# A change to a kernel

A Trainium2 kernel in Tile. Each change is traced through the code before it is run; then its result is given, and at the end why.

## The inputs

From the reference program:

~~~python
D_MODEL = 1024
BATCH = 1
SEQ = 256
DEPTH = 2
HEAD_DIM = 64
ATTN_WIDTH = D_MODEL // 2
ATTN_HEADS = ATTN_WIDTH // HEAD_DIM
KV_HEADS = 2
GROUP = ATTN_HEADS // KV_HEADS
IDX_HEADS = 16
IDX_DIM = 64
INDEX_TOPK = 256
Q_BLOCK = 128
CONV_WIDTH = D_MODEL // 4
CONV_KERNEL = 31
POOL_WIDTH = D_MODEL // 4
POOL_GROUPS = 4
POOL_GROUP_DIM = POOL_WIDTH // POOL_GROUPS
POOL_WINDOWS = (2, 4, 8, 16)
POOL_PAD = max(POOL_WINDOWS)
MIX_WIDTH = ATTN_WIDTH + CONV_WIDTH + POOL_WIDTH
D_FF = 4 * D_MODEL
PLE_DIM = 256
ROPE_THETA = 500000.0
ROPE_DIM = HEAD_DIM // 4
MAX_POS_OFFSET = 1024
NORM_EPS = 1e-6
LN_EPS = 1e-5
IN_SIZES = (
    ATTN_WIDTH,
    KV_HEADS * HEAD_DIM,
    KV_HEADS * HEAD_DIM,
    IDX_HEADS * IDX_DIM,
    IDX_DIM,
    IDX_HEADS,
    2 * CONV_WIDTH,
    POOL_WIDTH,
)
IN_WIDTH = int(sum(IN_SIZES))
IN_SPLITS = [int(v) for v in np.cumsum(IN_SIZES)[:-1]]
CHUNK = 64
EPS = 1e-6
LRU_WIDTH = D_MODEL
LRU_BLOCKS = 16
LRU_CONV = 4
LRU_C = 8.0
def setup_inputs(seed=0):
    out = dict(first_inputs(seed))
    for name, value in second_inputs(seed + 1).items():
        if name != "x":
            out[name + "_2"] = value
    return out
def setup_inputs(seed=0):
    import zlib
    import numpy as np
    out = dict(_drawn_inputs(seed))
    spreads = {}
    factors = {'conv_ln_b': 3.102,
     'ffn1_pre_g_2': 5.729,
     'ffn1_post_g_2': 8.0,
     'mix_pre_g_2': 2.745,
     'lru_conv_b_2': 5.661,
     'lru_b_a_2': 64.0,
     'lru_b_x_2': 64.0,
     'mix_post_g_2': 5.007,
     'ffn2_pre_g_2': 7.332,
     'ffn2_post_g_2': 26.484}
    for name, (base, spread) in spreads.items():
        noise = np.random.default_rng([zlib.crc32(name.encode()), seed]).standard_normal(out[name].shape)
        drawn = base * np.exp(spread * noise) if base else spread * noise
        out[name] = __import__('jax').numpy.asarray(drawn.astype(out[name].dtype))
    for name, factor in factors.items():
        out[name] = (out[name] * factor).astype(out[name].dtype)
    return out
~~~

## The kernel

This version passes the check below. Parts that the changes do not touch are left out, as marked.

~~~python
from contextlib import ExitStack
import numpy as np
import concourse.bass as bass
import concourse.tile as tile
from concourse import mybir
from concourse.masks import make_identity
from concourse._compat import with_exitstack
F32 = mybir.dt.float32
F32R = mybir.dt.float32r
BF16 = mybir.dt.bfloat16
I32 = mybir.dt.int32
AF = mybir.ActivationFunctionType
ALU = mybir.AluOpType
AX = mybir.AxisListType
P = 128
D = 1024
SEQ = 256
KD = D // P
LAG = 4
SLOTS = 8
RAW = 4
MID = 20
SMALL = 6
MP = 3
POOL_TAPS = 24
NEG = -1.0e30
GONE = -3.0e38
EPS = 1e-6
LN_EPS = 1e-5
WINDOWS = (2, 4, 8, 16)
CONV_K = 31
HIST = CONV_K - 1
DFF2 = 2816
GELU_C = 0.7978845608028654
MIX = {"xa": 0, "ya": 1024, "q": 2048, "k": 3072, "v": 4096, "g": 6144,
       "sb": 8192, "sc": 9216, "sh": 10240, "ga": 11264, "gb": 12288, "gc": 13312}
class Net:
    def __init__(self, ctx, tc, io, out):
        self.tc, self.nc, self.io, self.out = tc, tc.nc, io, out
        pool = lambda name, bufs, **k: ctx.enter_context(tc.tile_pool(name=name, bufs=bufs, **k))
# ... lines 41 to 45 left out
        self.ps = pool("ps", 2, space=bass.MemoryType.PSUM)
        self.cache = {}
        self.pos = [0, 0]
        self.who = 0
        self.last = [None, None]
        self.shared = {}
    def tile(self, shape, tag, dtype=F32, bufs=2, pool=None):
        return (pool or self.wk).tile(shape, dtype, tag=tag, name=tag, bufs=bufs)
    def mid(self, *shape):
        n = int(np.prod(shape))
        o = self.wk.tile([P, 528], F32, tag="mid", name="mid", bufs=MID)[:, :n]
        return o if len(shape) == 1 else self.shaped(o, shape)
    def small(self, *shape):
        n = int(np.prod(shape))
        o = self.wk.tile([P, 320], F32, tag="small", name="small", bufs=SMALL)[:, :n]
        return o if len(shape) == 1 else self.shaped(o, shape)
    @staticmethod
    def shaped(o, shape):
        names = "abcd"[:len(shape)]
        return o.rearrange("p (%s) -> p %s" % (" ".join(names), " ".join(names)), **dict(zip(names, shape)))
    def bank(self, tag):
        return self.ps.tile([P, 512], F32, tag=tag, name=tag, bufs={"mm": 2, "tr": 2, "acc": 4}[tag])
    def weights(self, t, load):
        i = self.pos[t]
        self.pos[t] += 1
        if t == 1:
            return self.cache.pop(i)
        nc = self.nc
        raw = self.raw_p.tile([P, 2, 512], F32, tag="raw", name="raw", bufs=RAW)
        hi = self.w_p.tile([P, 2, 512], F32R, tag="whi", name="whi", bufs=SLOTS)
        lo = self.w_p.tile([P, 2, 512], F32R, tag="wlo", name="wlo", bufs=SLOTS)
        width = load(raw)
        src = raw[:, :, :width]
        nc.scalar.activation(hi[:, :, :width], src, AF.Copy)
        nc.vector.tensor_sub(lo[:, :, :width], src, hi[:, :, :width].bitcast(F32))
        self.cache[i] = hi, lo
        return hi, lo
    def mm3(self, ps, lhs, k, rhs, j, width, start, stop):
        nc = self.nc
        xh, xl = lhs
        wh, wl = rhs
        o = ps[:, :width]
        nc.tensor.matmul(o, xh[:, k, :], wh[:, j, :width], start=start, stop=False)
        nc.tensor.matmul(o, xh[:, k, :], wl[:, j, :width], start=False, stop=False)
        self.last[self.who] = nc.tensor.matmul(o, xl[:, k, :], wh[:, j, :width], start=False, stop=stop)
    def cols(self, t, lhs, w, pieces, ps, ks=range(KD), first=True, last=True):
        ks = list(ks)
        width = sum(n for _, n in pieces)
        for c in range(0, len(ks), 2):
            k0 = ks[c]
            def load(raw):
                at = 0
                for c0, n in pieces:
                    src = w[k0 * P:(k0 + 2) * P, c0:c0 + n].rearrange("(k p) c -> p k c", p=P)
                    self.nc.sync.dma_start(raw[:, :, at:at + n], src)
                    at += n
                return width
            rhs = self.weights(t, load)
            for j in range(2):
                self.mm3(ps, lhs, k0 + j, rhs, j, width,
                         first and c + j == 0, last and c + j == len(ks) - 1)
            yield
    def rows(self, t, lhs, w, row0, nk, accs, first, last):
        for c in range(nk):
            def load(raw):
                self.nc.sync.dma_start(raw.rearrange("p h c -> p (h c)"),
                                       w[row0 + c * P:row0 + (c + 1) * P, :])
                return 512
            rhs = self.weights(t, load)
            for j in range(2):
                self.mm3(accs[j], lhs, c, rhs, j, 512, first and c == 0, last and c == nk - 1)
            yield
    def transpose(self, ps, j, src):
        self.nc.tensor.transpose(ps[:, j * P:(j + 1) * P], src, self.ident)
    def split(self, dst, k0, n, src):
        hi, lo = (d[:, k0:k0 + n, :] for d in dst)
        src = src.rearrange("p (k c) -> p k c", k=n)
        self.nc.scalar.activation(hi, src, AF.Copy)
        self.nc.vector.tensor_sub(lo, src, hi.bitcast(F32))
    def pair(self, n, tag, bufs):
        return (self.x_p.tile([P, n, P], F32R, tag=tag + "h", name=tag + "h", bufs=bufs),
                self.x_p.tile([P, n, P], F32R, tag=tag + "l", name=tag + "l", bufs=bufs))
    def turn(self, dst, k0, n, src):
        ps = self.bank("tr")
        for j in range(n):
            self.transpose(ps, j, src[:, j * P:(j + 1) * P])
        self.split(dst, k0, n, ps[:, :n * P])
    def turn_scaled(self, src, vec, c0):
        nc = self.nc
        dst = self.pair(KD, "x", 4)
        for half in range(2):
            ps = self.bank("tr")
            for j in range(4):
                self.transpose(ps, j, src[:, (4 * half + j) * P:(4 * half + j + 1) * P])
            for j in range(4):
                k = 4 * half + j
                s = ps[:, j * P:(j + 1) * P]
                g = vec[:, c0 + k:c0 + k + 1]
                self.last_act = nc.scalar.activation(dst[0][:, k, :], s, AF.Copy, scale=g)
                nc.vector.scalar_tensor_tensor(dst[1][:, k, :], s, g, dst[0][:, k, :].bitcast(F32),
                                               op0=ALU.mult, op1=ALU.subtract)
        return dst
    def rsqrt(self, sums, n, eps, half=False):
        g = self.nc.gpsimd
        m = sums[0].shape[-1]
        v = self.tile([P, 4], "rs_v", bufs=4)[:, :m]
        o = self.tile([P, 4], "rs_o", bufs=6)[:, :m]
        f = 4.0 if half else 1.0
        src = sums[0]
        if len(sums) == 2:
            g.tensor_add(v, sums[0], sums[1])
            src = v
        g.tensor_scalar(v, src, f / n, f * eps, op0=ALU.mult, op1=ALU.add)
        g.tensor_tensor(o, v, self.power[:, :m], op=ALU.pow)
        return o
    def sumsq(self, srcs):
        nc = self.nc
        ss = self.tile([P, 4], "ss", bufs=4)
        for j, src in enumerate(srcs):
            junk = self.tile([P, 1024], "junk", BF16, bufs=1)
            nc.scalar.activation(junk[:, :src.shape[-1]], src, AF.Square, accum_out=ss[:, j:j + 1])
        return [ss[:, j:j + 1] for j in range(len(srcs))]
    def scaled(self, src, f, tag):
        o = self.tile([P, 1], tag, bufs=4)
        self.nc.vector.tensor_scalar(o, src, f, None, op0=ALU.mult)
        return o
    def pre_norm(self, t, vec, c0):
        h = self.h[t]
        x = self.turn_scaled(h, vec, c0)
        with self.tc.issue_after(self.last_act.ins):
            ss = self.sumsq([h])
        return x, self.rsqrt(ss, D, EPS)
    def add_normed(self, t, accs, gain, half):
        nc, h = self.nc, self.h[t]
        r = self.rsqrt(self.sumsq(accs), D, EPS, half)
        tmp = [self.mid(512) for _ in range(2)]
        for j in range(2):
            nc.vector.tensor_mul(tmp[j], accs[j], gain[j])
        for j in range(2):
            c = slice(512 * j, 512 * j + 512)
            nc.vector.scalar_tensor_tensor(h[:, c], tmp[j], r, h[:, c], op0=ALU.mult, op1=ALU.add)
    def share(self, t, key, make):
        if t == 0:
            self.shared[key] = make()
        return self.shared[key]
    def gain(self, t, key, src):
        def make():
            halves = [self.mid(512) for _ in range(2)]
            for j, g in enumerate(halves):
                self.nc.sync.dma_start(g, src[512 * j:512 * j + 512].partition_broadcast(P))
            return halves
        return self.share(t, key, make)
    def setup(self):
        nc, io, cp = self.nc, self.io, self.cp
        self.h = [cp.tile([P, D], F32, tag="h%d" % t, name="h%d" % t) for t in range(2)]
        a = cp.tile([P, 86], F32, tag="v10", name="v1")
# ... lines 202 to 204 left out
        self.ident = cp.tile([P, P], F32, tag="ident", name="ident")
        make_identity(nc, self.ident)
        self.poolw = cp.tile([P, 2, P], F32, tag="poolw", name="poolw")
        nc.gpsimd.memset(self.poolw, 0.0)
        self.power = cp.tile([P, 4], F32, tag="power", name="power")
        nc.gpsimd.memset(self.power, -0.5)
        self.v1, self.v2 = [a], []
        for l in range(2):
            if l:
                a = cp.tile([P, 86], F32, tag="v11", name="v1")
                nc.scalar.dma_start(a, io["vec1"][1])
                self.v1.append(a)
            b = cp.tile([P, 112], F32, tag="v2%d" % l, name="v2")
            nc.scalar.dma_start(b, io["vec2"][l])
            self.v2.append(b)
    def setup_next(self):
        nc, io, cp = self.nc, self.io, self.cp
        self.rope1 = [self.rope_table(io["positions"][t], io["freq"][0:8], 8, "ra%d" % t) for t in range(2)]
        self.rope2 = [self.rope_table(io["positions_2"][t], io["freq"][8:136], P, "rb%d" % t) for t in range(2)]
        self.causal = cp.tile([P, SEQ], F32, tag="causal", name="causal")
# ... lines 225 to 227 left out
        self.cnt = cp.tile([P, 2, 16], F32, tag="cnt", name="cnt")
        nc.scalar.dma_start(self.cnt, io["pool_count"])
        self.decay = cp.tile([P, 4, 2, P], F32, tag="decay", name="decay")
        nc.scalar.dma_start(self.decay, io["decay"])
        self.hln = []
        for l in range(2):
            w = cp.tile([P, 4], F32, tag="hln%d" % l, name="hln")
            nc.vector.tensor_scalar(w, self.v1[l][:, 18:22], 0.5, None, op0=ALU.mult)
            self.hln.append(w)
    def setup_late(self):
        nc, cp = self.nc, self.cp
        self.lam = []
        for l in range(2):
            w = cp.tile([P, KD], F32, tag="lam%d" % l, name="lam")
# ... lines 242 to 247 left out
            nc.scalar.activation(e, e, AF.Exp)
            nc.vector.tensor_scalar(q, e, 1.0, None, op0=ALU.add)
            nc.scalar.activation(w, q, AF.Ln)
            d = self.small(KD)
            nc.vector.tensor_scalar(d, q, -1.0, None, op0=ALU.add)
            nc.vector.tensor_sub(d, e, d)
            nc.vector.reciprocal(q, q)
            nc.vector.tensor_mul(d, d, q)
            nc.vector.tensor_add(w, w, d)
            nc.vector.tensor_scalar(m, m, 0.0, None, op0=ALU.max)
            nc.vector.tensor_add(w, w, m)
            nc.vector.tensor_scalar(w, w, -2.0, None, op0=ALU.mult)
            self.lam.append(w)
        self.hb = []
        for l in range(2):
            w = cp.tile([P, 16], F32, tag="hb%d" % l, name="hb")
            nc.vector.tensor_scalar(w, self.v2[l][:, 64:80], 0.5, None, op0=ALU.mult)
            self.hb.append(w)
    def rope_table(self, pos, freq, n, tag):
        nc, cp = self.nc, self.cp
        pi_i = self.tile([P, 1], "rp_i", I32, bufs=2)
        nc.scalar.dma_start(pi_i, pos)
        pf = self.tile([P, 1], "rp_f", bufs=2)
# ... lines 271 to 273 left out
        nc.scalar.dma_start(a, freq.partition_broadcast(P))
        nc.vector.tensor_scalar(a, a, pf, None, op0=ALU.mult)
        nc.vector.tensor_scalar(k, a, float(1.0 / (2.0 * np.pi)), 12582912.0, op0=ALU.mult, op1=ALU.add)
        nc.vector.tensor_scalar(k, k, -12582912.0, None, op0=ALU.add)
        c1 = 6.28125
        c2 = float(np.float32(np.round((2.0 * np.pi - c1) * 2.0 ** 20) / 2.0 ** 20))
# ... lines 280 to 284 left out
        cos = cp.tile([P, 2, n], F32, tag=tag + "c", name=tag + "c")
        sin = cp.tile([P, 2, n], F32, tag=tag + "s", name=tag + "s")
        nc.scalar.activation(sin[:, 1, :], a, AF.Sin)
        nc.vector.tensor_scalar(sin[:, 0, :], sin[:, 1, :], -1.0, None, op0=ALU.mult)
        nc.vector.tensor_scalar(k, a, -1.0, None, op0=ALU.mult)
        nc.vector.tensor_tensor(a, a, k, op=ALU.max)
        nc.vector.tensor_scalar(a, a, -1.0, float(np.pi / 2), op0=ALU.mult, op1=ALU.add)
# ... lines 292 to 294 left out
    def turned(self, a, b, x, table, n):
        v = self.nc.vector
        cos, sin = table
        m = cos.shape[-1]
        v.tensor_mul(a, x, cos[:, None, :, :].to_broadcast([P, n, 2, m]))
        for i in range(2):
            v.tensor_mul(b[:, :, i, :], x[:, :, 1 - i, :], sin[:, None, i, :].to_broadcast([P, n, m]))
    def block1(self, t, l):
        nc, io = self.nc, self.io
        vec = self.v1[l]
        w_in = io["w_in"][l]
        kT = self.share(t, ("kT", l), lambda: self.tile([P, SEQ], "kT", bufs=1))
        kiT = self.share(t, ("kiT", l), lambda: self.tile([P, SEQ], "kiT", bufs=1))
        vv = self.share(t, ("v", l), lambda: self.tile([P, 2, P], "vv", bufs=1))
        mine = slice(t * P, (t + 1) * P)
        x, r = self.pre_norm(t, vec, 0)
        hr = self.scaled(r, 0.5, "hr")
        qT = self.mid(4, P)
        qiT = [self.mid(4, P) for _ in range(2)]
        y = self.pair(KD, "x", 4)
        self.local_start(t, l)
        ps = self.bank("mm")
        yield from self.cols(t, x, w_in, [(2384, 256)], ps)
        a = self.small(256)
        nc.scalar.activation(a, ps[:, :256], AF.Copy, scale=r)
        self.local_fill(t, self.pool_in, 16, a)
        ps = self.bank("mm")
        yield from self.cols(t, x, w_in, [(1872, 512)], ps)
        a = self.small(256)
        th = self.small(256)
        nc.scalar.activation(a, ps[:, :256], AF.Copy, scale=hr)
        nc.scalar.activation(th, ps[:, 256:], AF.Tanh, scale=hr)
        nc.vector.scalar_tensor_tensor(a, th, 1.0, a, op0=ALU.add, op1=ALU.mult)
        self.local_fill(t, self.conv_in, HIST, a)
        if t == 1:
            self.pool_all()
            self.conv_all(l)
        S = (t + 1) * P
        idx = self.small(SEQ)[:, :S]
        ps = self.bank("mm")
        yield from self.cols(t, x, w_in, [(1536, 336)], ps)
        u = self.mid(512)
        wi = self.tile([P, 16], "wi", bufs=2)
        nc.scalar.activation(u[:, :320], ps[:, :320], AF.Copy, scale=r)
        nc.scalar.activation(wi, ps[:, 320:336], AF.Copy, scale=r)
        self.rotate(t, u[:, 0:320], 5)
        nc.vector.tensor_copy(u[:, 384:448], u[:, 256:320])
        nc.vector.tensor_copy(u[:, 448:512], u[:, 256:320])
        tr = self.bank("tr")
        for j, c in enumerate((384, 0, 128)):
            self.transpose(tr, j, u[:, c:c + P])
        nc.vector.tensor_copy(kiT[:, mine], tr[:, :P])
        nc.scalar.copy(qiT[1][:, 2:4, :].rearrange("p a b -> p (a b)"), tr[:, P:3 * P])
        self.score_index(t, 3, wi, qiT, kiT, idx, True)
        ps = self.bank("mm")
        yield from self.cols(t, x, w_in, [(640, 128), (512, 128), (768, 256)], ps)
        u = self.mid(512)
        nc.scalar.activation(u[:, 128:], ps[:, 128:], AF.Copy, scale=r)
        nc.scalar.activation(vv[:, t, :], ps[:, :128], AF.Copy, scale=r)
        self.rotate(t, u[:, 128:512], 6)
        tr = self.bank("tr")
        for j, c in enumerate((256, 384, 128)):
            self.transpose(tr, j, u[:, c:c + P])
        nc.scalar.copy(qiT[0][:, 0:2, :].rearrange("p a b -> p (a b)"), tr[:, :2 * P])
        nc.vector.tensor_copy(kT[:, mine], tr[:, 2 * P:3 * P])
        self.score_index(t, 0, wi, qiT, kiT, idx, False)
        ps = self.bank("mm")
        yield from self.cols(t, x, w_in, [(1024, 512)], ps)
        u = self.mid(512)
        nc.scalar.activation(u, ps, AF.Copy, scale=r)
        self.rotate(t, u, 8)
        tr = self.bank("tr")
        for j in range(4):
            self.transpose(tr, j, u[:, j * P:(j + 1) * P])
        for b in range(2):
            nc.scalar.copy(qiT[b][:, 2 - 2 * b:4 - 2 * b, :].rearrange("p a b -> p (a b)"),
                           tr[:, 2 * b * P:2 * (b + 1) * P])
        self.score_index(t, 1, wi, qiT, kiT, idx, False)
        self.score_index(t, 2, wi, qiT, kiT, idx, False)
        self.select(t, idx)
        self.pool_finish(t, l, y)
        self.conv_finish(t, l, y)
        ps = self.bank("mm")
        yield from self.cols(t, x, w_in, [(0, 512)], ps)
        u = self.mid(512)
        nc.scalar.activation(u.rearrange("p (g k d) -> p k g d", g=4, k=2),
                             ps.rearrange("p (k g d) -> p k g d", g=4, k=2), AF.Copy, scale=r)
        self.rotate(t, u, 8)
        tr = self.bank("tr")
        for j in range(4):
            self.transpose(tr, j, u[:, j * P:(j + 1) * P])
        nc.scalar.copy(qT.rearrange("p a b -> p (a b)"), tr)
        self.attention(t, idx, qT, kT, vv, y)
        g = self.gain(t, ("mixpost", l), io["norm_mix_post"][l])
        accs = [self.bank("acc"), self.bank("acc")]
        for ks, first in ((range(4, 8), True), (range(4), False)):
            for j in range(2):
                yield from self.cols(t, y, io["w_out"][l], [(512 * j, 512)], accs[j], ks, first, not first)
        self.add_normed(t, accs, g, False)
        x, r = self.pre_norm(t, vec, 8)
        g = self.gain(t, ("mlppost", l), io["norm_mlp_post"][l])
        accs = [self.bank("acc"), self.bank("acc")]
        todo = None
        for c in range(8):
            ps = self.bank("mm")
            yield from self.cols(t, x, io["w_up"][l], [(512 * c, 512)], ps)
            s = self.mid(512)
            nc.scalar.activation(s, ps, AF.Relu, scale=r)
            nc.vector.tensor_mul(s, s, s)
            m = self.pair(4, "m", MP)
            self.turn(m, 0, 4, s)
            if todo:
                yield from self.rows(t, todo[0], io["w_down"][l], 512 * todo[1], 4, accs, todo[1] == 0, False)
            todo = (m, c)
        yield from self.rows(t, todo[0], io["w_down"][l], 512 * todo[1], 4, accs, False, True)
        self.add_normed(t, accs, g, False)
        pe = self.small(256)
        nc.sync.dma_start(pe, io["p"][l, t * P:(t + 1) * P, :])
        pT = self.pair(4, "m", MP)
        self.turn(pT, 0, 2, pe)
        accs = [self.bank("mm"), self.bank("mm")]
        yield from self.rows(t, pT, io["ple_proj"][l], 0, 2, accs, True, True)
        ple = [self.mid(512) for _ in range(2)]
        for j in range(2):
# ... lines 419 to 421 left out
        for half in range(2):
            self.turn(x, 4 * half, 4, h[:, 512 * half:512 * half + 512])
        for j in range(2):
            ps = self.bank("mm")
            yield from self.cols(t, x, io["ple_gate"][l], [(512 * j, 512)], ps)
            c = slice(512 * j, 512 * j + 512)
            s = self.mid(512)
# ... lines 429 to 431 left out
    def rotate(self, t, u, n):
        x = u.rearrange("p (h s d) -> p h s d", s=8, d=8)[:, :, 0:2, :]
        a, b = (self.tile([P, 8, 2, 8], tag, bufs=1)[:, :n] for tag in ("ro_a", "ro_b"))
        self.turned(a, b, x, self.rope1[t], n)
        self.nc.vector.tensor_add(x, a, b)
    def score_index(self, t, jj, wi, qiT, kiT, idx, first):
        nc = self.nc
        S = (t + 1) * P
        banks = [self.bank("acc") for _ in range(2)]
        for i in range(2):
            for e in range(2):
                q = slice(64 * e, 64 * e + 64)
                nc.tensor.matmul(banks[e][:, i * S:(i + 1) * S], qiT[jj // 2][q, 2 * (jj % 2) + i, :], kiT[q, :S],
                                 start=True, stop=True)
        for e in range(2):
            rl = self.mid(512)
            nc.scalar.activation(rl[:, :2 * S], banks[e][:, :2 * S], AF.Relu)
            for i in range(2):
                hd = 4 * jj + 2 * i + e
                before = self.causal[:, P - t * P:SEQ] if first and e == i == 0 else idx
                nc.vector.scalar_tensor_tensor(idx, rl[:, i * S:(i + 1) * S], wi[:, hd:hd + 1], before,
                                               op0=ALU.mult, op1=ALU.add)
    def select(self, t, idx):
        nc = self.nc
        for j in range(8):
            m8 = self.tile([P, 8], "m8", bufs=2)
            nc.vector.max(m8, idx)
            nc.vector.match_replace(idx, m8, idx, GONE)
        nc.vector.tensor_scalar(idx, idx, -2.0e38, NEG, op0=ALU.is_gt, op1=ALU.mult)
        last = idx[:, t * P:(t + 1) * P]
        nc.vector.tensor_add(last, last, self.causal[:, P:])
    def attention(self, t, idx, qT, kT, vv, y):
        nc = self.nc
        S = (t + 1) * P
        nt = t + 1
        sc = [self.mid(2, SEQ) for _ in range(4)]
        mx = self.tile([P, 4, 2], "mx", bufs=2)
        for gg in range(2):
            banks = [self.bank("acc") for _ in range(2)]
            for i in range(2):
                for e in range(2):
                    q = slice(64 * e, 64 * e + 64)
                    nc.tensor.matmul(banks[e][:, i * S:(i + 1) * S], qT[q, 2 * gg + i, :], kT[q, :S],
                                     start=True, stop=True)
            for e in range(2):
                for i in range(2):
                    nc.vector.tensor_tensor_reduce(
                        sc[2 * gg + i][:, e, :S], banks[e][:, i * S:(i + 1) * S], idx, scale=1.0, scalar=GONE,
                        op0=ALU.add, op1=ALU.max, accum_out=mx[:, 2 * gg + i, e:e + 1])
        nm = self.tile([P, 4, 2], "nm", bufs=2)
        nc.vector.tensor_scalar(nm, mx, -0.125, None, op0=ALU.mult)
        sm = self.tile([P, 4, 2], "sm", bufs=2)
        per = 4 // nt
        pT = []
        for c in range(8 // per):
            tr = self.bank("tr")
            p = self.mid(per, nt, P)
            pT.append(p)
            for n in range(per):
                g, e = divmod(c * per + n, 2)
                s = sc[g][:, e, :S]
                nc.scalar.activation(s, s, AF.Exp, scale=0.125, bias=nm[:, g, e:e + 1],
                                     accum_out=sm[:, g, e:e + 1])
                for b in range(nt):
                    self.transpose(tr, n * nt + b, s[:, b * P:(b + 1) * P])
            if c % 2:
                nc.vector.tensor_copy(p.rearrange("p a b c -> p (a b c)"), tr)
            else:
                nc.scalar.copy(p.rearrange("p a b c -> p (a b c)"), tr)
        nc.vector.reciprocal(sm, sm)
        po = self.bank("acc")
        for i in range(8):
            g, e = divmod(i, 2)
            for b in range(nt):
                nc.tensor.matmul(po[:, 64 * (4 * e + g):64 * (4 * e + g) + 64], pT[i // per][:, i % per, b, :],
                                 vv[:, b, 64 * e:64 * e + 64], start=(b == 0), stop=(b == nt - 1))
        o = self.mid(512)
        nc.vector.tensor_mul(o.rearrange("p (e g d) -> p e g d", e=2, g=4),
                             po.rearrange("p (e g d) -> p e g d", e=2, g=4),
                             sm.rearrange("p g e -> p e g")[:, :, :, None].to_broadcast([P, 2, 4, 64]))
        self.turn(y, 0, 4, o)
    def local_start(self, t, l):
        nc, io = self.nc, self.io
        if t:
            return
        self.pw = self.mid(2, 256)
        nc.sync.dma_start(self.pw, io["conv_pw"][l].rearrange("(k p) c -> p k c", p=P))
        src = io["pool_w"][l].rearrange("(a b) c d -> b c a d", b=2)
        for b in range(2):
            nc.sync.dma_start(self.poolw[64 * b:64 * b + 64, :, 64 * b:64 * b + 64], src[b])
        self.pool_in = [self.mid(16 + SEQ) for _ in range(2)]
        self.conv_in = [self.tile([P, HIST + SEQ], "cvi%d" % j, bufs=1) for j in range(2)]
        for j in range(2):
            nc.vector.memset(self.pool_in[j][:, :16], 0.0)
            nc.vector.memset(self.conv_in[j][:, :HIST], 0.0)
    def local_fill(self, t, bufs, n, a):
        tr = self.bank("tr")
        for j in range(2):
            self.transpose(tr, j, a[:, j * P:(j + 1) * P])
        for j in range(2):
            self.nc.scalar.copy(bufs[j][:, n + t * P:n + (t + 1) * P], tr[:, j * P:(j + 1) * P])
    def pool_all(self):
        v = self.nc.vector
        W = 16 + SEQ
        self.pool_out = self.mid(2, SEQ)
        for j in range(2):
            x = self.pool_in[j]
            sums = {1: x}
            for w in (1, 2, 4, 8)[:2 + 2 * j]:
                lo = 2 * w - 1
                part = slice(0, P) if 2 * w < WINDOWS[2 * j + 1] else slice(64, P)
                nxt = self.small(W)
                v.tensor_add(nxt[part, lo:], sums[w][part, lo:], sums[w][part, w - 1:W - w])
                sums[2 * w] = nxt
            win = sums[WINDOWS[2 * j + 1]]
            v.tensor_copy(win[0:64, 16:], sums[WINDOWS[2 * j]][0:64, 16:])
            o = self.pool_out[:, j, :]
            v.scalar_tensor_tensor(o, win[:, 16:], self.cnt[:, j, 15:16], x[:, 16:], op0=ALU.mult, op1=ALU.subtract)
            v.tensor_mul(win[:, 16:32], win[:, 16:32], self.cnt[:, j, :])
            v.tensor_sub(o[:, 0:16], win[:, 16:32], x[:, 16:32])
    def pool_finish(self, t, l, y):
        nc, vec = self.nc, self.v1[l]
        ps = self.bank("tr")
        for j in range(2):
            nc.tensor.matmul(ps[:, j * P:(j + 1) * P], self.poolw[:, j, :],
                             self.pool_out[:, j, t * P:(t + 1) * P], start=True, stop=True)
        for j in range(2):
            s = ps[:, j * P:(j + 1) * P]
            sc = vec[:, 22 + j:23 + j]
            nc.scalar.activation(y[0][:, 6 + j, :], s, AF.Copy, scale=sc)
            nc.vector.scalar_tensor_tensor(y[1][:, 6 + j, :], s, sc, y[0][:, 6 + j, :].bitcast(F32),
                                           op0=ALU.mult, op1=ALU.subtract)
    def conv_all(self, l):
        nc, vec = self.nc, self.v1[l]
        self.conv_out = [self.tile([P, SEQ], "cvo%d" % j, bufs=1) for j in range(2)]
        for j, mine in ((0, range(POOL_TAPS, CONV_K)), (1, range(CONV_K))):
            w = vec[:, 24 + CONV_K * j:24 + CONV_K * (j + 1)]
            x, o = self.conv_in[j], self.conv_out[j]
            for n, k in enumerate(mine):
                if n == 0:
                    nc.vector.tensor_scalar(o, x[:, k:k + SEQ], w[:, k:k + 1], vec[:, 16 + j:17 + j],
                                            op0=ALU.mult, op1=ALU.add)
                else:
                    nc.vector.scalar_tensor_tensor(o, x[:, k:k + SEQ], w[:, k:k + 1], o,
                                                   op0=ALU.mult, op1=ALU.add)
        w = vec[:, 24:24 + CONV_K]
        x, o = self.conv_in[0], self.conv_out[0]
        acc = None
        for k in range(POOL_TAPS):
            part = self.tile([P, SEQ], "part", bufs=2)
            nc.gpsimd.tensor_mul(part, x[:, k:k + SEQ], w[:, k:k + 1].to_broadcast([P, SEQ]))
            if acc is not None:
                nc.gpsimd.tensor_add(part, part, acc)
            acc = part
        if acc is not None:
            nc.gpsimd.tensor_add(o, o, acc)
    def conv_finish(self, t, l, y):
        nc, vec, pw = self.nc, self.v1[l], self.pw
        tr = self.bank("tr")
        with self.tc.issue_after(self.last[t].ins):
            for j in range(2):
                self.transpose(tr, j, self.conv_out[j][:, t * P:(t + 1) * P])
        st = self.tile([P, 6], "bns", bufs=2)
        mv = self.tile([P, 2], "bna", bufs=2)
        nc.vector.bn_stats(st, tr[:, :256])
        nc.vector.bn_aggr(mv, st)
        r = self.rsqrt([mv[:, 1:2]], 1.0, LN_EPS)
        n = self.small(256)
        nc.vector.tensor_scalar(n, tr[:, :256], mv[:, 0:1], r, op0=ALU.subtract, op1=ALU.mult)
        tr = self.bank("tr")
        z = self.small(2, P)
        th = self.small(2, P)
        hl = self.hln[l]
        for j in range(2):
            self.transpose(tr, j, n[:, j * P:(j + 1) * P])
        for j in range(2):
            src = tr[:, j * P:(j + 1) * P]
            nc.scalar.activation(z[:, j, :], src, AF.Identity, scale=hl[:, j:j + 1], bias=hl[:, 2 + j:3 + j])
        nc.scalar.activation(th, z, AF.Tanh)
        nc.vector.scalar_tensor_tensor(z, th, 1.0, z, op0=ALU.add, op1=ALU.mult)
        ps = self.bank("tr")
        for d in range(2):
            for k in range(2):
                nc.tensor.matmul(ps[:, d * P:(d + 1) * P], pw[:, k, d * P:(d + 1) * P], z[:, k, :],
                                 start=(k == 0), stop=(k == 1))
        self.split(y, 4, 2, ps[:, :2 * P])
    def swiglu(self, t, l, name, c0):
        nc, io = self.nc, self.io
        x, r = self.pre_norm(t, self.v2[l], c0)
        g = self.gain(t, (name, l), io[name + "_post_g_2"][l])
        hr = self.scaled(r, 0.5, "hr")
        hrr = self.tile([P, 1], "hrr", bufs=4)
        nc.vector.tensor_mul(hrr, hr, r)
        w1, w2 = io[name + "_w_in_2"][l], io[name + "_w_out_2"][l]
        accs = [self.bank("acc"), self.bank("acc")]
        todo = None
        for c in range(11):
            ps = self.bank("mm")
            yield from self.cols(t, x, w1, [(256 * c, 256), (DFF2 + 256 * c, 256)], ps)
            th = self.small(256)
            up = self.small(256)
            nc.scalar.activation(th, ps[:, :256], AF.Tanh, scale=hr)
            nc.scalar.activation(up, ps[:, 256:], AF.Copy, scale=hrr)
            nc.vector.scalar_tensor_tensor(th, th, 1.0, ps[:, :256], op0=ALU.add, op1=ALU.mult)
            nc.vector.tensor_mul(th, th, up)
            m = self.pair(4, "m", MP)
            self.turn(m, 0, 2, th)
            if todo:
                yield from self.rows(t, todo[0], w2, 256 * todo[1], 2, accs, todo[1] == 0, False)
            todo = (m, c)
        yield from self.rows(t, todo[0], w2, 256 * todo[1], 2, accs, False, True)
        self.add_normed(t, accs, g, True)
    def gated(self, t, x, hr, w, name, accs, mix):
        nc = self.nc
        for j in range(2):
            ps = self.bank("mm")
            yield from self.cols(t, x, w, [(MIX[name] + 512 * j, 512)], ps)
            th = self.mid(512)
            nc.scalar.activation(th, ps, AF.Tanh, scale=hr)
            if name == "ga":
                nc.vector.scalar_tensor_tensor(mix[j], th, 1.0, accs[j], op0=ALU.add, op1=ALU.mult)
            else:
                nc.vector.scalar_tensor_tensor(th, th, 1.0, accs[j], op0=ALU.add, op1=ALU.mult)
                nc.vector.tensor_add(mix[j], mix[j], th)
    def history(self, t, key, buf, n):
        if t == 0:
            self.nc.vector.memset(buf[:, :, :n], 0.0)
            self.shared[key] = buf
        else:
            self.nc.vector.tensor_copy(buf[:, :, :n], self.shared[key][:, :, P:])
    def features(self, ps, scale, buf, k0, n):
        nc = self.nc
        s = self.mid(512)
        nc.scalar.activation(s, ps, AF.Copy, scale=scale)
        tr = self.bank("tr")
        for i in range(4):
            self.transpose(tr, i, s[:, i * P:(i + 1) * P])
        nc.scalar.copy(buf[:, k0:k0 + 4, n:], tr.rearrange("p (k c) -> p k c", k=4))
    def mixer(self, t, l):
        nc, io = self.nc, self.io
# ... lines 672 to 675 left out
        rr = self.tile([P, 1], "rr", bufs=4)
        nc.vector.tensor_mul(rr, r, r)
        parts = []
        for j in range(2):
            ps = self.bank("mm")
            yield from self.cols(t, x, w, [(MIX["xa"] + 512 * j, 512)], ps)
            buf = self.mid(4, 3 + P)
            self.features(ps, r, buf, 0, 3)
            self.history(t, ("xa", l, j), buf, 3)
            parts.append(self.lru_gates(t, l, j, buf))
        ha = self.recurrence(t, l, parts)
        y = self.pair(KD, "x", 4)
        for j in range(2):
            ps = self.bank("mm")
            yield from self.cols(t, x, w, [(MIX["ya"] + 512 * j, 512)], ps)
            v = self.mid(512)
            z = self.mid(512)
# ... lines 693 to 704 left out
        mix = [self.mid(512) for _ in range(2)]
        todo = None
        for hd in range(4):
            ps = self.bank("mm")
            yield from self.cols(t, x, w, [(MIX["q"] + 256 * hd, 256), (MIX["k"] + 256 * hd, 256)], ps)
            sT = self.ret_scores(t, l, hd, r, ps)
            ps = self.bank("mm")
# ... lines 712 to 729 left out
        bufs = [self.mid(4, 2 + P) for _ in range(2)]
# ... lines 731 to 767 left out
        accs = [self.bank("acc"), self.bank("acc")]
# ... lines 769 to 778 left out
        accs = [self.bank("acc"), self.bank("acc")]
        yield from self.rows(t, y, io["w_mix_out_2"][l], 0, KD, accs, True, True)
        self.add_normed(t, accs, gpost, False)
    def block_diagonal(self, t, l, n, j):
        def make():
            o = self.mid(4, P)
            self.nc.gpsimd.memset(o, 0.0)
            src = self.io["lru_w_%s_2" % n][l].rearrange("(a b) i j -> b i a j", b=2)
            for b in range(2):
                self.nc.sync.dma_start(o[64 * b:64 * b + 64, :, 64 * b:64 * b + 64], src[b][:, 4 * j:4 * j + 4, :])
            return o
        return self.share(t, ("lru", l, n, j), make)
# ... lines 791 to 819 left out
        for _ in range(3):
# ... lines 821 to 825 left out
    def recurrence(self, t, l, parts):
# ... lines 827 to 829 left out
        if t == 0:
            self.shared[("ha", l)] = self.tile([P, KD], "hlast", bufs=2)
# ... lines 832 to 850 left out
        tr = self.bank("tr")
# ... lines 852 to 856 left out
        ks = [qk] if t == 0 else [qk, self.shared[("qk", l, hd, 0)]]
# ... lines 858 to 864 left out
    def ret_out(self, t, l, hd, hr, sT, g):
        nc = self.nc
        po = self.bank("mm")
        for i in range(t + 1):
            nc.tensor.matmul(po, sT[:, i, :], self.shared[("rv", l, hd, t - i)], start=(i == 0), stop=(i == t))
        rs = self.rsqrt(self.sumsq([po]), 512, EPS)
        sc = self.tile([P, 1], "rsc", bufs=2)
        nc.vector.tensor_mul(sc, rs, hr)
        nc.vector.scalar_tensor_tensor(g, po, sc, g, op0=ALU.mult, op1=ALU.mult)
        m = self.pair(4, "m", MP)
        self.turn(m, 0, 4, g)
        return m
    def program(self, t, layers):
        for b, l in layers:
            if b == 1:
                yield from self.block1(t, l)
            else:
                yield from self.swiglu(t, l, "ffn1", 0)
                yield from self.mixer(t, l)
                yield from self.swiglu(t, l, "ffn2", 16)
        self.nc.scalar.dma_start(self.out[t * P:(t + 1) * P, :], self.h[t])
# ... lines 886 to 890 left out
        live = [True, True]
# ... lines 892 to 906 left out
LAYERS = ((1, 0), (1, 1), (2, 0), (2, 1))
@with_exitstack
def build(ctx, tc, io, out, layers=LAYERS):
    Net(ctx, tc, io, out).run(layers)
_BIG = ["w_in", "conv_pw", "pool_w", "w_out", "norm_mix_post", "w_up", "w_down", "norm_mlp_post",
# ... lines 912 to 949 left out
def kernel(**inputs):
    import concourse.bacc as bacc
    from concourse.bass_utils import run_bass_kernel_spmd
    nc = bacc.Bacc("TRN2", target_bir_lowering=False, num_devices=1)
    arrays = _pack(inputs)
    io = {k: nc.dram_tensor(k, v.shape, mybir.dt.from_np(v.dtype), kind="ExternalInput").ap()
          for k, v in arrays.items()}
    out = nc.dram_tensor("out", (SEQ, D), F32, kind="ExternalOutput").ap()
    with tile.TileContext(nc) as tc:
        build(tc, io, out)
    r = run_bass_kernel_spmd(nc, [arrays], core_ids=[0])
    return r.results[0]["out"].reshape(1, SEQ, D)
~~~

## The check

Each version is built for the chip and then run in the instruction-level simulator with its race detector on. The run must end, and the outputs must be finite and agree with the reference within bounds. A version can fail by a data race, a semaphore race, a deadlock, NaN or inf, wrong values, a read of memory that it has not written, or a refusal by the build. The simulator fills memory that was never written with NaN and refuses most reads of bytes that still belong to an earlier tile. Tile gives a tile its slot at its first write; tiles of one tag take their slots in the order in which the code first writes them, while other ready work may be reordered; a deadlock over slots is found when the kernel is built.

## Change 1, to the kernel above

~~~diff
--- before.py
+++ after.py
@@ -49,6 +49,7 @@
         self.who = 0
         self.last = [None, None]
         self.shared = {}
+        self.chains = [([], []), ([], [])]
     def tile(self, shape, tag, dtype=F32, bufs=2, pool=None):
         return (pool or self.wk).tile(shape, dtype, tag=tag, name=tag, bufs=bufs)
     def mid(self, *shape):
@@ -104,6 +105,7 @@
             for j in range(2):
                 self.mm3(ps, lhs, k0 + j, rhs, j, width,
                          first and c + j == 0, last and c + j == len(ks) - 1)
+            self.tick(t)
             yield
     def rows(self, t, lhs, w, row0, nk, accs, first, last):
         for c in range(nk):
@@ -114,7 +116,24 @@
             rhs = self.weights(t, load)
             for j in range(2):
                 self.mm3(accs[j], lhs, c, rhs, j, 512, first and c == 0, last and c == nk - 1)
+            self.tick(t)
             yield
+    def after(self, t, steps, side=0):
+        self.chains[t][side].append(steps)
+    def tick(self, t):
+        for chain in self.chains[t]:
+            while chain:
+                try:
+                    next(chain[0])
+                    break
+                except StopIteration:
+                    chain.pop(0)
+    def drain(self, t, side=(0, 1)):
+        for i in side:
+            chain = self.chains[t][i]
+            while chain:
+                for _ in chain.pop(0):
+                    pass
     def transpose(self, ps, j, src):
         self.nc.tensor.transpose(ps[:, j * P:(j + 1) * P], src, self.ident)
     def split(self, dst, k0, n, src):
@@ -130,6 +149,9 @@
         for j in range(n):
             self.transpose(ps, j, src[:, j * P:(j + 1) * P])
         self.split(dst, k0, n, ps[:, :n * P])
+    def turned_later(self, dst, n, src):
+        self.turn(dst, 0, n, src)
+        yield
     def turn_scaled(self, src, vec, c0):
         nc = self.nc
         dst = self.pair(KD, "x", 4)
@@ -317,7 +339,7 @@
         yield from self.cols(t, x, w_in, [(2384, 256)], ps)
         a = self.small(256)
         nc.scalar.activation(a, ps[:, :256], AF.Copy, scale=r)
-        self.local_fill(t, self.pool_in, 16, a)
+        self.after(t, self.local_fill(t, self.pool_in, 16, a))
         ps = self.bank("mm")
         yield from self.cols(t, x, w_in, [(1872, 512)], ps)
         a = self.small(256)
@@ -325,71 +347,88 @@
         nc.scalar.activation(a, ps[:, :256], AF.Copy, scale=hr)
         nc.scalar.activation(th, ps[:, 256:], AF.Tanh, scale=hr)
         nc.vector.scalar_tensor_tensor(a, th, 1.0, a, op0=ALU.add, op1=ALU.mult)
-        self.local_fill(t, self.conv_in, HIST, a)
-        if t == 1:
-            self.pool_all()
-            self.conv_all(l)
+        self.after(t, self.local_fill(t, self.conv_in, HIST, a, l))
         S = (t + 1) * P
         idx = self.small(SEQ)[:, :S]
+        wi = self.tile([P, 16], "wi", bufs=2)
+        score = lambda jj: self.score_index(t, jj, wi, qiT, kiT, idx, jj == 3)
+        flat = lambda q: q.rearrange("p a b -> p (a b)")
+        def keys_index(u):
+            tr = self.bank("tr")
+            for j, c in enumerate((384, 0, 128)):
+                self.transpose(tr, j, u[:, c:c + P])
+            nc.vector.tensor_copy(kiT[:, mine], tr[:, :P])
+            nc.scalar.copy(flat(qiT[1][:, 2:4, :]), tr[:, P:3 * P])
+            yield
+            score(3)
+            yield
+        def keys(u):
+            tr = self.bank("tr")
+            for j, c in enumerate((256, 384, 128)):
+                self.transpose(tr, j, u[:, c:c + P])
+            nc.scalar.copy(flat(qiT[0][:, 0:2, :]), tr[:, :2 * P])
+            nc.vector.tensor_copy(kT[:, mine], tr[:, 2 * P:3 * P])
+            yield
+            score(0)
+            yield
+        def queries_index(u):
+            tr = self.bank("tr")
+            for j in range(4):
+                self.transpose(tr, j, u[:, j * P:(j + 1) * P])
+            for b in range(2):
+                nc.scalar.copy(flat(qiT[b][:, 2 - 2 * b:4 - 2 * b, :]), tr[:, 2 * b * P:2 * (b + 1) * P])
+            yield
+            score(1)
+            score(2)
+            self.select(t, idx)
+            yield
+        def queries(u):
+            tr = self.bank("tr")
+            for j in range(4):
+                self.transpose(tr, j, u[:, j * P:(j + 1) * P])
+            nc.scalar.copy(flat(qT), tr)
+            yield
+            yield from self.attention(t, idx, qT, kT, vv, y)
         ps = self.bank("mm")
         yield from self.cols(t, x, w_in, [(1536, 336)], ps)
         u = self.mid(512)
-        wi = self.tile([P, 16], "wi", bufs=2)
         nc.scalar.activation(u[:, :320], ps[:, :320], AF.Copy, scale=r)
         nc.scalar.activation(wi, ps[:, 320:336], AF.Copy, scale=r)
         self.rotate(t, u[:, 0:320], 5)
         nc.vector.tensor_copy(u[:, 384:448], u[:, 256:320])
         nc.vector.tensor_copy(u[:, 448:512], u[:, 256:320])
-        tr = self.bank("tr")
-        for j, c in enumerate((384, 0, 128)):
-            self.transpose(tr, j, u[:, c:c + P])
-        nc.vector.tensor_copy(kiT[:, mine], tr[:, :P])
-        nc.scalar.copy(qiT[1][:, 2:4, :].rearrange("p a b -> p (a b)"), tr[:, P:3 * P])
-        self.score_index(t, 3, wi, qiT, kiT, idx, True)
+        self.after(t, keys_index(u))
         ps = self.bank("mm")
         yield from self.cols(t, x, w_in, [(640, 128), (512, 128), (768, 256)], ps)
         u = self.mid(512)
         nc.scalar.activation(u[:, 128:], ps[:, 128:], AF.Copy, scale=r)
         nc.scalar.activation(vv[:, t, :], ps[:, :128], AF.Copy, scale=r)
         self.rotate(t, u[:, 128:512], 6)
-        tr = self.bank("tr")
-        for j, c in enumerate((256, 384, 128)):
-            self.transpose(tr, j, u[:, c:c + P])
-        nc.scalar.copy(qiT[0][:, 0:2, :].rearrange("p a b -> p (a b)"), tr[:, :2 * P])
-        nc.vector.tensor_copy(kT[:, mine], tr[:, 2 * P:3 * P])
-        self.score_index(t, 0, wi, qiT, kiT, idx, False)
+        self.after(t, keys(u))
         ps = self.bank("mm")
         yield from self.cols(t, x, w_in, [(1024, 512)], ps)
         u = self.mid(512)
         nc.scalar.activation(u, ps, AF.Copy, scale=r)
         self.rotate(t, u, 8)
-        tr = self.bank("tr")
-        for j in range(4):
-            self.transpose(tr, j, u[:, j * P:(j + 1) * P])
-        for b in range(2):
-            nc.scalar.copy(qiT[b][:, 2 - 2 * b:4 - 2 * b, :].rearrange("p a b -> p (a b)"),
-                           tr[:, 2 * b * P:2 * (b + 1) * P])
-        self.score_index(t, 1, wi, qiT, kiT, idx, False)
-        self.score_index(t, 2, wi, qiT, kiT, idx, False)
-        self.select(t, idx)
-        self.pool_finish(t, l, y)
-        self.conv_finish(t, l, y)
+        self.after(t, queries_index(u))
         ps = self.bank("mm")
         yield from self.cols(t, x, w_in, [(0, 512)], ps)
         u = self.mid(512)
         nc.scalar.activation(u.rearrange("p (g k d) -> p k g d", g=4, k=2),
                              ps.rearrange("p (k g d) -> p k g d", g=4, k=2), AF.Copy, scale=r)
         self.rotate(t, u, 8)
-        tr = self.bank("tr")
-        for j in range(4):
-            self.transpose(tr, j, u[:, j * P:(j + 1) * P])
-        nc.scalar.copy(qT.rearrange("p a b -> p (a b)"), tr)
-        self.attention(t, idx, qT, kT, vv, y)
+        self.after(t, queries(u))
+        self.pool_finish(t, l, y)
+        self.after(t, self.conv_finish(t, l, y), 1)
         g = self.gain(t, ("mixpost", l), io["norm_mix_post"][l])
         accs = [self.bank("acc"), self.bank("acc")]
-        for ks, first in ((range(4, 8), True), (range(4), False)):
+        for ks in (range(6, 8), range(4, 6), range(4)):
+            if ks[0] == 4:
+                self.drain(t, (1,))
+            elif ks[0] == 0:
+                self.drain(t)
             for j in range(2):
-                yield from self.cols(t, y, io["w_out"][l], [(512 * j, 512)], accs[j], ks, first, not first)
+                yield from self.cols(t, y, io["w_out"][l], [(512 * j, 512)], accs[j], ks, ks[0] == 6, ks[0] == 0)
         self.add_normed(t, accs, g, False)
         x, r = self.pre_norm(t, vec, 8)
         g = self.gain(t, ("mlppost", l), io["norm_mlp_post"][l])
@@ -402,7 +441,7 @@
             nc.scalar.activation(s, ps, AF.Relu, scale=r)
             nc.vector.tensor_mul(s, s, s)
             m = self.pair(4, "m", MP)
-            self.turn(m, 0, 4, s)
+            self.after(t, self.turned_later(m, 4, s))
             if todo:
                 yield from self.rows(t, todo[0], io["w_down"][l], 512 * todo[1], 4, accs, todo[1] == 0, False)
             todo = (m, c)
@@ -467,7 +506,7 @@
         sc = [self.mid(2, SEQ) for _ in range(4)]
         mx = self.tile([P, 4, 2], "mx", bufs=2)
         for gg in range(2):
-            banks = [self.bank("acc") for _ in range(2)]
+            banks = [self.bank("tr") for _ in range(2)]
             for i in range(2):
                 for e in range(2):
                     q = slice(64 * e, 64 * e + 64)
@@ -478,6 +517,7 @@
                     nc.vector.tensor_tensor_reduce(
                         sc[2 * gg + i][:, e, :S], banks[e][:, i * S:(i + 1) * S], idx, scale=1.0, scalar=GONE,
                         op0=ALU.add, op1=ALU.max, accum_out=mx[:, 2 * gg + i, e:e + 1])
+        yield
         nm = self.tile([P, 4, 2], "nm", bufs=2)
         nc.vector.tensor_scalar(nm, mx, -0.125, None, op0=ALU.mult)
         sm = self.tile([P, 4, 2], "sm", bufs=2)
@@ -499,7 +539,8 @@
             else:
                 nc.scalar.copy(p.rearrange("p a b c -> p (a b c)"), tr)
         nc.vector.reciprocal(sm, sm)
-        po = self.bank("acc")
+        yield
+        po = self.bank("tr")
         for i in range(8):
             g, e = divmod(i, 2)
             for b in range(nt):
@@ -509,7 +550,9 @@
         nc.vector.tensor_mul(o.rearrange("p (e g d) -> p e g d", e=2, g=4),
                              po.rearrange("p (e g d) -> p e g d", e=2, g=4),
                              sm.rearrange("p g e -> p e g")[:, :, :, None].to_broadcast([P, 2, 4, 64]))
+        yield
         self.turn(y, 0, 4, o)
+        yield
     def local_start(self, t, l):
         nc, io = self.nc, self.io
         if t:
@@ -524,12 +567,16 @@
         for j in range(2):
             nc.vector.memset(self.pool_in[j][:, :16], 0.0)
             nc.vector.memset(self.conv_in[j][:, :HIST], 0.0)
-    def local_fill(self, t, bufs, n, a):
+    def local_fill(self, t, bufs, n, a, l=None):
         tr = self.bank("tr")
         for j in range(2):
             self.transpose(tr, j, a[:, j * P:(j + 1) * P])
         for j in range(2):
             self.nc.scalar.copy(bufs[j][:, n + t * P:n + (t + 1) * P], tr[:, j * P:(j + 1) * P])
+        if t == 1 and l is not None:
+            self.pool_all()
+            self.conv_all(l)
+        yield
     def pool_all(self):
         v = self.nc.vector
         W = 16 + SEQ
@@ -598,6 +645,7 @@
         r = self.rsqrt([mv[:, 1:2]], 1.0, LN_EPS)
         n = self.small(256)
         nc.vector.tensor_scalar(n, tr[:, :256], mv[:, 0:1], r, op0=ALU.subtract, op1=ALU.mult)
+        yield
         tr = self.bank("tr")
         z = self.small(2, P)
         th = self.small(2, P)
@@ -609,12 +657,14 @@
             nc.scalar.activation(z[:, j, :], src, AF.Identity, scale=hl[:, j:j + 1], bias=hl[:, 2 + j:3 + j])
         nc.scalar.activation(th, z, AF.Tanh)
         nc.vector.scalar_tensor_tensor(z, th, 1.0, z, op0=ALU.add, op1=ALU.mult)
+        yield
         ps = self.bank("tr")
         for d in range(2):
             for k in range(2):
                 nc.tensor.matmul(ps[:, d * P:(d + 1) * P], pw[:, k, d * P:(d + 1) * P], z[:, k, :],
                                  start=(k == 0), stop=(k == 1))
         self.split(y, 4, 2, ps[:, :2 * P])
+        yield
     def swiglu(self, t, l, name, c0):
         nc, io = self.nc, self.io
         x, r = self.pre_norm(t, self.v2[l], c0)
@@ -635,7 +685,7 @@
             nc.vector.scalar_tensor_tensor(th, th, 1.0, ps[:, :256], op0=ALU.add, op1=ALU.mult)
             nc.vector.tensor_mul(th, th, up)
             m = self.pair(4, "m", MP)
-            self.turn(m, 0, 2, th)
+            self.after(t, self.turned_later(m, 2, th))
             if todo:
                 yield from self.rows(t, todo[0], w2, 256 * todo[1], 2, accs, todo[1] == 0, False)
             todo = (m, c)
~~~

### Trace

1. The hunks in order.
   - `__init__`: `self.chains`, two lists per token tile.
   - `cols` and `rows`: `self.tick(t)` after each weight chunk's matmuls, before `yield`.
   - New `after`, `tick`, `drain`, `turned_later`: Python lists of generators.
   - `block1`: both `local_fill` calls, the index/key/query transposes, scores, `select` and attention are queued. `wi` is made earlier; `pool_finish` moves after the `(0, 512)` columns; `conv_finish` goes to side 1. The w_out k ranges become 6-7, 4-5, 0-3. The MLP turn is queued.
   - `attention`: score banks and `po` go from tag `acc` (4) to `tr` (2); yields added.
   - `local_fill`: gains `l` and calls `pool_all`/`conv_all`. `conv_finish`: yields added.
   - `swiglu`: the turn of `th` is queued.

2. Generator mechanics. `next(chain[0])` runs one step and breaks; on `StopIteration` the entry is popped and the next one is tried in the same tick. `drain` continues a half-run generator through `for _ in chain.pop(0)`. The printed callers of the three functions that became generators wrap them in `after` or use `yield from`. `mixer` and `run` are partly left out, and nothing is assumed about hidden calls.

3. Trips of `block1`, as chunks per t. A is 1-4, B 5-8, C 9-12, D 13-16, E 17-20, F 21-24, w_out 25-32.
   - Tick 5 runs the pool fill, and tick 9 the conv fill (with `pool_all` and `conv_all` for t=1).
   - Tick 13 runs the `keys_index` transposes, tick 14 `score(3)`; tick 15 pops.
   - Tick 17 runs the `keys` transposes, tick 18 `score(0)`.
   - Tick 21 runs the `queries_index` transposes, tick 22 scores 1, 2 and `select`.
   - Tick 25 runs the `queries` transposes and conv part 1; tick 26 attention scores and conv part 2. `drain(t, (1,))` then emits conv part 3.
   - Tick 27 runs softmax, tick 28 `po`. `drain(t)` emits `self.turn(y, 0, 4, o)`.

4. Does any w_out matmul read `y` before it is written? Chunks 25-26 read k 6-7, written by `pool_finish` just before. Chunks 27-28 read k 4-5, written by `self.split(y, 4, 2, ...)`, which the side 1 drain has emitted. Chunks 29-32 read k 0-3, emitted by the full drain. Closed.

5. Accumulation flags. `ks[0] == 6` gives start only on the first matmul of each `accs[j]`; `ks[0] == 0` with `c + j == len(ks) - 1` gives stop only on the last. The two accumulators are separate banks, and everything ticked in between writes other tiles. Both t follow the same order of 1+1+1+1+2+2 chunks, so `self.cache.pop(i)` still returns matching weights.

6. Score order. `jj == 3` passes `first`, and `score(3)` is the first emitted, so `idx` starts from `causal`. Score 0 reads `qiT[0]` 0-1 from `keys`; scores 1 and 2 read `qiT[0]` 2-3 and `qiT[1]` 0-1 from `queries_index`. Each write is one step earlier on the same chain. `u` is passed as an argument, so its later reassignment does not matter; the other captured names are not rebound in printed lines before the drain.

7. Does t=0 consume `pool_out` and `conv_out` before t=1 has them emitted? t=0 now needs them at the end of chunk 24 and at tick 25; t=1 emits them at its tick 9. Previously t=0 needed them after chunk 20 and t=1 emitted them after chunk 8. The permitted lag grows from 12 to about 15 chunks, so a schedule satisfying the old form satisfies this one. The scheduling loop in `run` is left out; `LAG = 4` suggests a lag of four chunks, used below. The t=1 pool fill comes at tick 5, ahead of its `pool_all`.

8. Can `tr`, with two slots, deadlock now that attention uses it? It is enough that each generator step holds at most two `tr` tiles and releases them before yielding. Conv part 1 ends with the `tensor_scalar` read of `tr`; part 2 ends after the `activation` reads; part 3 after `split`. Attention takes two banks per `gg`, each read by `tensor_tensor_reduce` before the next pair; softmax takes one per `c`, copied out at once; `po` is read by `tensor_mul` before its yield. No `tr` tile stays open across a yield, so at most two are live in code order.

9. Are the operands legal in the new banks? `banks[e]` holds 2·S ≤ 512 columns. Its row tile is fixed by `e`, so row tiles 0 and 64 go to different banks; the Trainium skill's PSUM page makes two row tiles in one bank the hazard. Reuse of a slot waits for the VectorE read. Each score group is a single `start=True` matmul, so clearing the bank's bits harms no open sum. In `po` the groups run one after another on disjoint 64-column ranges, and a later start clears bits, not data, as that page states. `tensor_tensor_reduce` still has one PSUM input.

10. The `acc` slots. t=0 holds two from chunk 26 to its `add_normed` after 32. The second score pair reuses the first after its Relu reads. Later t=1 takes its w_out pair while t=0 still holds its own: 4. Attention no longer asks for more, which is what makes this fit.

11. The `small` slots (6). `a` lives until the next phase's first tick, and `idx` from tick 14 to 26. At t=0's tick 26, `idx` of both tiles, `n`, `z` and `th` make 5, and side 0 runs first, releasing t=0's `idx`. `pool_all` runs at t=1's tick 9, near t=0's 13, before either `idx` is written. In `swiglu`, `th` lives until the first following tick, at most two smalls per t. Closed.

12. The `mid` slots (20). At t=0's attention: `pw` 1, `pool_out` 1, gain 2, `qT` 1, `sc` 4, `pT` 2, `o` 1 = 12, with t=1's `qiT` 2, `u` and two `rl` making about 17. At t=1's attention: gain 2, `pw` 1, `qT` 1, `sc` 4, `pT` 4, `o` 1 = 13, with t=0's `tmp` 2, new gain 2 and `s` 1 making about 18. Under 20, with little room, and the exact interleaving is in unseen `run`.

13. The queued MLP turns. In `swiglu`, m0 is turned at the first tick of c=1's columns. For middle c, `rows` of m(c-1) ticks after its first chunk and emits the turn of m(c); the next `rows` reads it a whole columns phase later. At the end, `rows` of m9 has two ticks: the first emits the turn of m10, the second pops it, then `rows` of m10 reads. `block1` with `nk = 4` behaves the same for m6 and m7. The first write of `m` moves later and its last read stays, so pressure on `MP = 3` falls.

14. Other lifetimes. `y` is first written four chunks later than before, once `x`'s last columns are emitted, so tag `x` has less overlap. `wi` is one per t for two slots; `mx`, `nm` and `sm` likewise. `issue_after(self.last[t].ins)` names an earlier matmul, and no yield lies inside its `with`, so the edge points backwards. No buffer or PSUM tag grows.

15. Weighing. No step left a fault standing. The riskiest new access is attention's scores in the two `tr` banks amid interleaved work, closed by the reads of `banks[e]` preceding the first `yield`. The residual risk is `mid` pressure under the unseen interleaving, which would appear as a slot deadlock at build. The forecast is a pass.

Verdict before the run: it passes the check (chance of passing: 87 in 100).

### Result

The version passed the check.

## Why change 1 passed

A near version deadlocked:

~~~text
DeadlockException: Deadlock detected!
Tile acc_1429 (needed by I-1431, InstMatmult from kernel.py::513) is waiting for a slot of tag 'acc' (without tag= or offset=, a tile's tag is its name) of pool 'ps' (bufs=4); all of that tag's slots are held by acc_1104, acc_1105, acc_1379, acc_1380.
Tile whi_1704 (needed by I-1707, InstActivation from kernel.py::80) is waiting for a slot of tag 'whi' (without tag= or offset=, a tile's tag is its name) of pool 'w' (bufs=8); all of that tag's slots are held by whi_1353, whi_1407, whi_1459, whi_1524, whi_1619, whi_1644, whi_1662, whi_1680.
[cut]
~~~

From that version to this one:

~~~diff
--- before.py
+++ after.py
@@ -507,5 +507,5 @@
         mx = self.tile([P, 4, 2], "mx", bufs=2)
         for gg in range(2):
-            banks = [self.bank("acc") for _ in range(2)]
+            banks = [self.bank("tr") for _ in range(2)]
             for i in range(2):
                 for e in range(2):
@@ -541,5 +541,5 @@
         nc.vector.reciprocal(sm, sm)
         yield
-        po = self.bank("acc")
+        po = self.bank("tr")
         for i in range(8):
             g, e = divmod(i, 2)
~~~

The easiest place to break was the `acc` tag, which has four slots. The change queues attention, so its chunks now run after `accs = [self.bank("acc"), self.bank("acc")]` has opened the w_out accumulators. Those cannot close until `self.turn(y, 0, 4, o)` has supplied the last k range. Attention that needs `acc` would then wait on banks that wait on attention.

The near version did that. Its message has acc_1429, for a matmul at kernel.py::513, waiting while acc_1104, acc_1105, acc_1379 and acc_1380 hold all four slots. Counted from the header of its diff, that place is attention's score matmul. The holders are likely the w_out pairs of both token tiles: at a lag of four chunks, t=1 reaches its scores at tick 26 while t=0 is at chunk 30 of 32. By its data only t=1's own pair needs this attention in order to close; the printed part of the message does not say why t=0's pair could not close first. The `whi` wait is likely a consequence, since cached weights stay held until t=1 uses them.

Here `banks = [self.bank("tr") for _ in range(2)]` and `po = self.bank("tr")` take the demand off `acc`. It fits two `tr` slots because each step's readers of `tr` are emitted before its `yield`. The message shows only the first pair blocked; `po` alone left in `acc` was not run. The rule comes from the code and the message. In the kernel before the change, attention ended before its own tile's w_out pair opened.

On a chip. No chip run of this version is shown, and a pass in the simulator leaves that open.

The trace in hindsight. The forecast was right. Step 10 decided it: 2 + 2 accumulator banks fill `acc`, and "Attention no longer asks for more". Step 8 supplied the other half, that no `tr` tile stays open across a yield. Steps 10, 11 and 12 rest on a lag of four chunks, guessed in step 7 from `LAG = 4` because the loop in `run` is left out. The pass settles the doubt in steps 12 and 15 about `mid`: the build found no slot deadlock with 20 slots. It does not confirm the counts of 17 and 18.

To carry over. When work is deferred into a phase that holds open accumulators and depends on that work, count the PSUM slots of each tag the deferred work asks for against the accumulators of every interleaved stream. Check too that the tag it uses instead is released before each yield.
